# A change to a kernel

A Trainium2 kernel in Tile. Each change is traced through the code before it is run; then its result is given, and at the end why.

## The inputs

From the reference program:

~~~python
D_MODEL = 1024
BATCH = 1
SEQ = 256
DEPTH = 2
HEAD_DIM = 64
ROT_DIM = HEAD_DIM // 4
ROPE_THETA = 500000.0
DIL_GROUPS = ((128, 1), (512, 4), (2048, 16))
HEADS_PER_DIL_GROUP = 2
N_HEADS_A = len(DIL_GROUPS) * HEADS_PER_DIL_GROUP
N_HEADS_B = 6
N_HEADS_M = 4
MOBA_BLOCK = 256
MOBA_TOPK = 3
MOBA_Q_CHUNK = 32
N_MEM = 256
D_FF = 4 * D_MODEL
N_BRANCH = 3
WIDTH_A = N_HEADS_A * HEAD_DIM
WIDTH_A_OUT = HEADS_PER_DIL_GROUP * HEAD_DIM
WIDTH_B = N_HEADS_B * HEAD_DIM
WIDTH_M = N_HEADS_M * HEAD_DIM
D_IN = 3 * WIDTH_A + 3 * WIDTH_B + WIDTH_M + N_BRANCH * D_MODEL
RMS_EPS = 1e-6
NEG_INF = -1e30
DEPTH_2 = 1
GRID_W = 64
CTX_LEN = 256
MLA_HEADS = 8
QK_NOPE = 128
QK_ROPE = 64
V_DIM = 128
Q_LORA = 384
KV_LORA = 256
ROPE_BASE = 10000.0
ROPE_PAIRS = QK_ROPE // 4
Q_BLOCK = 128
ATTN_SCALE = (QK_NOPE + QK_ROPE) ** -0.5
MLA_WIDTH = MLA_HEADS * V_DIM
ML_HEADS = 4
ML_INNER = 1024
ML_HEAD_DIM = ML_INNER // ML_HEADS
QKV_BLOCK = 4
QKV_NBLK = ML_INNER // QKV_BLOCK
def setup_inputs(seed=0):
    out = dict(first_inputs(seed))
    for name, value in second_inputs(seed + 1).items():
        if name != "x":
            out[name + "_2"] = value
    return out
def setup_inputs(seed=0):
    import zlib
    import numpy as np
    out = dict(_drawn_inputs(seed))
    spreads = {}
    factors = {'norm_mix': 2.823,
     'norm_mem': 8.0,
     'ctx_2': 3.395,
     'b_mod_2': 3.679,
     'norm1_2': 8.0,
     'q_norm_2': 8.0,
     'w_uq_2': 3.277,
     'kv_norm_2': 8.0,
     'conv_b_2': 8.0,
     'w_gate_2': 2.681,
     'ml_norm_2': 47.966,
     'ml_skip_2': 8.0,
     'norm2_2': 8.0,
     'final_norm_2': 7.953}
    for name, (base, spread) in spreads.items():
        noise = np.random.default_rng([zlib.crc32(name.encode()), seed]).standard_normal(out[name].shape)
        drawn = base * np.exp(spread * noise) if base else spread * noise
        out[name] = jnp.asarray(drawn.astype(out[name].dtype))
    for name, factor in factors.items():
        out[name] = (out[name] * factor).astype(out[name].dtype)
    return out
~~~

## The kernel

This version passes the check below. Parts that the changes do not touch are left out, as marked.

~~~python
from contextlib import ExitStack
import numpy as np
import concourse.bass as bass
import concourse.tile as tile
from concourse import mybir
from concourse._compat import with_exitstack
FT = mybir.dt.float32
FR = mybir.dt.float32r
AF = mybir.ActivationFunctionType
OP = mybir.AluOpType
AX = mybir.AxisListType
PSUM = bass.MemoryType.PSUM
NEG = -1e30
EPS = 1e-6
PIECE = 512
WR = 4
WH = 4
FA = 3.0
FM = 2.0
# ... lines 20 to 26 stand in the diff
HR = 40
HK = 20
KE = {2: (0, 2), 3: (2, 4)}
HQ = 20
LP = (2, 1, 2)
E1 = 3
NP = (2, 6)
NL = 3
MS = 2
LAST = (4, 2, 1, 1)
HP = 40
MR = 8
SH0 = 0.0
SH1 = (0.34, 0.34, 0.34)
SH2 = 0.34
SH3 = 0.2
NG = 1
FX = (2.0, 5.0, 1.0, 4.0)
FL = 2.0
FG = 1.0
FRO = (3.0, 4.0)
FS = (4.0, 0.4, 0.8, 3.0, 1.0)
def shape_constants():
    f = np.float32
    P = 128
    cols, parts = {}, []
    n = 0
    def add(name, a):
        nonlocal n
        a = np.asarray(a, f).reshape(P, -1)
        cols[name] = (n, n + a.shape[1])
        n += a.shape[1]
        parts.append(a)
    q = np.arange(256)[:, None]
    k = np.arange(256)[None, :]
    cau = q >= k
    dil = np.stack([cau & (q - k <= 128), cau & ((q - k) % 4 == 0), cau & ((q - k) % 16 == 0)], 1)
    inv = (1.0 / (f(500000.0) ** (np.arange(0, 16, 2, dtype=f) / f(16)))).astype(f)
    ang = np.arange(256, dtype=f)[:, None] * inv[None]
    inv2 = (f(10000.0) ** (-np.arange(16, dtype=f) / f(16))).astype(f)
    C = np.zeros((64, 256), f)
    S = np.zeros((64, 256), f)
    for h, pos in enumerate((np.repeat(np.arange(4, dtype=f), 64), np.tile(np.arange(64, dtype=f), 4))):
        a = (pos[:, None] * inv2).astype(f).T
        for half in range(2):
            r = slice(h * 32 + half * 16, h * 32 + half * 16 + 16)
            C[r] = np.cos(a)
            S[r] = np.sin(a) * (-1 if half == 0 else 1)
    i = np.arange(P)
    add("ident", np.eye(P))
    add("ones", np.ones((P, P)))
    add("iota", np.tile(np.arange(32) + 1, (P, 1)))
    add("quad", i[:, None] // 32 == np.arange(4)[None])
    add("bdm", i[:, None] // 4 == np.arange(32)[None])
    add("gsum", (i[:, None] % 32) == np.arange(16)[None])
    split = [n]
    add("C2", np.concatenate([C, C]))
    add("S2", np.concatenate([S, S]))
    add("trif", i[:, None] <= i[None])
    add("trib", i[:, None] >= i[None])
    add("mskf", np.where(i[None] <= i[:, None], 0, NEG))
    add("mskb", np.where(i[None] >= i[:, None], 0, NEG))
    split.append(n)
    add("cos", np.cos(ang).reshape(2, P, 8).transpose(1, 0, 2))
    add("sin", np.sin(ang).reshape(2, P, 8).transpose(1, 0, 2))
    add("dil0", np.where(dil[:P, :, :P], 0, NEG))
    add("dil1", np.where(dil[P:], 0, NEG))
    add("cau0", np.where(cau[:P, :P], 0, NEG))
    add("cau1", np.where(cau[P:], 0, NEG))
    return np.ascontiguousarray(np.concatenate(parts, 1)), cols, split
def feat(v):
    v = np.asarray(v, np.float32).reshape(-1)
    return v.reshape(-1, 128).T
def vec_layout():
    sizes = [("g_mix", 16), ("g_mem", 16), ("g_mlp", 16), ("g_fin", 8), ("c", 8), ("cc", 8), ("b_mod", 48),
             ("n1", 8), ("qn", 3), ("kvn", 2), ("cw", 40), ("cb", 8), ("mln", 8), ("mls", 8), ("n2", 8),
             ("fn", 8), ("bg", 16), ("wq4", 32), ("wk4", 32), ("wv4", 32), ("wrt", 128), ("wgt", 24 * 64), ("wqr", 128)]
    cols, n = {}, 0
    for k, s in sizes:
        cols[k] = (n, n + s)
# ... lines 107 to 194 left out
def fused_kernel(ctx: ExitStack, tc: tile.TileContext, I, out):
# ... lines 196 to 202 left out
    wrp = ctx.enter_context(tc.tile_pool(name="wrp", bufs=WR, reuse_waits="tile"))
# ... lines 204 to 251 left out
        t = wrp.tile([128, 2048], FT, tag="wr", name="wr")
# ... lines 253 to 360 left out
        with tc.high_priority(offset=HR):
# ... lines 362 to 368 left out
        with tc.high_priority(offset=HB):
# ... lines 370 to 396 left out
        wkm = wrp.tile([128, 2048], FT, tag="wr", name="wr").rearrange("p (k n) -> p k n", k=8)
# ... lines 398 to 675 left out
        for pre, (S, T), after in units + [(None, (None, None), None)]:
# ... lines 677 to 799 left out
    def modulated(src, rb, sc, sh, tp, emit, eng=None):
# ... lines 801 to 861 left out
        split_x(rope2(kp, tp), *kpe)
        yield None
        o = fl_tile("p6")
        yield from w_stationary(load_w(I["w_in2"][6]), xs, o)
        for k in range(2):
            split_x(o[:, k * 256:(k + 1) * 256], qh[:, 1 + k], ql[:, 1 + k], vc("qn", 1 + k))
            t = tp.tile([128, 256], FT, tag="sq", name="sq", bufs=2)
            A.square(t, o[:, k * 256:(k + 1) * 256])
            V.tensor_tensor(ss, ss, t, op=OP.add)
        yield None
        rqb = tp.tile([128, 256], FT, tag="rb", name="rqb", bufs=2)
        turns = []
        def turn(src, d):
            heads_apart(rope2(src, tp)[:, None, :], d[:, None])
        for c in (2, 0, 1):
            w = load_w(I["w_uq"][c])
            os_ = []
            ob = None if c in QF else wk_tile("uq")
            for hf in range(2):
                o = ob[:, hf * 512:hf * 512 + 512] if ob is not None else fl_tile("uq")
                yield from w_stationary(w[:, :, hf * 256:(hf + 1) * 256], (qh, ql), o)
                os_.append(o)
                if c == 2 and hf == 0:
                    rq = rstd_cols(ss, 384, "q")
                elif c == 2:
                    bcast_rows(rq, rqb)
                elif turns:
                    turn(*turns.pop(0))
            for hf, o in enumerate(os_):
                b = c * 4 + hf * 2
                if c < 2:
                    V.tensor_tensor(qn[b // 2], pair(o), both(rqb), op=OP.mult)
                else:
                    qs = tp.tile([128, 2, 256], FT, tag="qs", name="qs", bufs=2)
                    V.tensor_tensor(qs, pair(o), both(rqb), op=OP.mult)
                    turns += [(qs[:, m], qp[b - 8 + m]) for m in range(2)]
            yield None
    def gate_weights(wg, tp):
        V.memset(wg, 0.0)
        w = tp.tile([128, nv - nvw], FT, tag="yh", name="wgt")
        nc.sync.dma_start(out=w, in_=I["vecs"][:, nvw:])
        t = w[:, :1536].rearrange("p (f k c) -> p f k c", f=24, k=4)
        for i, n in enumerate(("wq4", "wk4", "wv4")):
            u = t[:, i * 8:(i + 1) * 8]
            G.tensor_tensor(u, u, vc(n, 0, 32).rearrange("p (f k) -> p f k", k=4)[:, :, :, None].to_broadcast(
                [128, 8, 4, 16]), op=OP.mult)
            yield
        for i in (0, 2):
            V.tensor_reduce(wg[:, 8 * (i // 2):8 * (i // 2) + 8, 0:16], t[:, i * 8:(i + 1) * 8].rearrange(
                "p f k c -> p f c k"), axis=AX.X, op=OP.add)
            yield
        u = w[:, 1536:].rearrange("p (f i k) -> p f i k", f=8, i=4)
        V.tensor_tensor(u, u, vc("wk4", 0, 32).rearrange("p (f k) -> p f k", k=4)[:, :, None, :].to_broadcast(
            [128, 8, 4, 4]), op=OP.mult)
        V.tensor_reduce(vc("wq4", 0, 32).rearrange("p (f i) -> p f i", i=4), u, axis=AX.X, op=OP.add)
        yield
        s = t[:, 0:8, 0]
        V.tensor_reduce(s, t[:, 8:16].rearrange("p f k c -> p f c k"), axis=AX.X, op=OP.add)
        V.tensor_tensor(s, s, wg[:, 0:8, 0:16], op=OP.add)
        V.tensor_scalar(wg[:, 0:8, 0:16], s, 0.5, None, op0=OP.mult)
    def ml_features(xs, xc, kT, vex, gp, wg, tp, before=()):
        xm = tp.tile([128, 8, 260], FT, tag="xm", name="xm")
        V.memset(xm[:, :, 0:2], 0.0)
        V.memset(xm[:, :, 258:260], 0.0)
        def conv(j):
            for k in (2 * j, 2 * j + 1):
                pre = tp.tile([128, 256], FT, tag="pre", name="pre", bufs=2)
                A.activation(pre, xm[:, k, 0:256], AF.Identity, scale=vc("cw", k), bias=vc("cb", k))
                for w in range(1, 5):
                    V.scalar_tensor_tensor(pre, xm[:, k, w:w + 256], vc("cw", w * 8 + k), pre, op0=OP.mult,
                                           op1=OP.add)
                th = tp.tile([128, 256], FT, tag="cth", name="cth", bufs=2)
                A.activation(th, pre, AF.Tanh, scale=0.5)
                V.scalar_tensor_tensor(xc[:, k], th, 1.0, pre, op0=OP.add, op1=OP.mult)
        for j in range(4):
            o = fl_tile("xm")
            yield from w_stationary(load_w(I["w_in2"][j]), xs, o)
            A.copy(xm[:, 2 * j:2 * j + 2, 2:258], pair(o))
            if CV[j] is not None:
                conv(CV[j])
# ... lines 942 to 948 stand in the diff
            return b
        def per_token(o, n, src, f):
            for j in range(2):
                b = diagonal(n, f, j)
                for t in range(2):
                    c0 = t * 256 + j * 128
                    mm(o[:, c0:c0 + 128], src[:, f + j, t * 128:(t + 1) * 128], b, j == 0 and t == 0, True)
        def per_feature(o, n, f):
            for j in range(2):
                mm(o[:, j * 256:(j + 1) * 256], diagonal(n, f, j), xc[:, f + j], j == 0, True)
        def tokens(o):
            return o[:, 0:512].rearrange("p (t n) -> p t n", t=2)
        def products(f):
            o = acc_tile("bd")
            per_token(o, "wv4", xm[:, :, 2:258], f)
            with tc.high_priority(offset=HQ):
                V.tensor_copy(vex[:, :, f // 2], tokens(o))
            o = fl_tile("bd")
            per_feature(o, "wq4", f)
            with tc.high_priority(offset=HQ):
                A.activation(kT[:, f:f + 2], pair(o), AF.Copy, scale=1.0 / 64)
            for j in range(2):
                for i, rhs in enumerate((xc[:, f + j], xm[:, f + j, 2:258])):
                    g = 2 * j + i
                    mm(og[32 * g:32 * g + 32, 0:256], wg[:, i * 8 + f + j], rhs, f == 0, f == 6)
        drain(before)
        for f in (0, 2, 4, 6):
            products(f)
            if CV[4 + f // 2] is not None:
                conv(CV[4 + f // 2])
            yield 2.6
            yield None
        A.copy(gp[-1], og[:, 0:256])
    def gates_per_token(gp, gt):
        ps = acc_tile("gtm")
        for t in range(2):
            mm(ps[:, t * 16:(t + 1) * 16], gp[:, t * 128:(t + 1) * 128], cv("gsum"), t == 0, True)
        V.tensor_tensor(gt[:, :, 0:8], ps[:, 0:32].rearrange("p (t c) -> p t c", t=2)[:, :, 0:8],
                        vc("bg", 0, 8)[:, None, :].to_broadcast([128, 2, 8]), op=OP.add)
        for t in range(2):
            V.tensor_tensor(gt[:, 1 - t, 8:16], ps[:, t * 16 + 8:t * 16 + 16], vc("bg", 8, 8), op=OP.add)
    def log_gates(gt, gc, tp):
        g4 = gt.rearrange("p t (d i h) -> p t d i h", d=2, i=2)
        fv, iv = g4[:, :, :, 1, :], g4[:, :, :, 0, :]
        lf = tp.tile([128, 2, 2, 4], FT, tag="lf", name="lf")
        mn = tp.tile([128, 2, 2, 4], FT, tag="mn", name="mn")
        A.activation(lf, fv, AF.Abs)
        A.activation(lf, lf, AF.Exp, scale=-1.0)
        A.activation(lf, lf, AF.Ln, bias=1.0)
        V.tensor_scalar(mn, fv, 0.0, None, op0=OP.min)
        V.tensor_tensor(lf, mn, lf, op=OP.subtract)
        yield 0.3
        yield None
        ps = acc_tile("cum")
        cum = ps[:, 0:16].rearrange("p (t d h) -> p t d h", t=2, d=2)
        mm(cum[:, :, 0], cv("trif"), lf[:, :, 0], True, True)
        mm(cum[:, :, 1], cv("trib"), lf[:, :, 1], False, True)
        mm(ps[:, 16:32], ones, lf.rearrange("p t d h -> p (t d h)"), False, True)
        V.tensor_copy(gc[:, 1:3], ps[:, 0:32].rearrange("p (x t c) -> p x t c", x=2, t=2))
        V.tensor_tensor(gc[:, 0].rearrange("p t (d h) -> p t d h", d=2), iv,
                        gc[:, 1].rearrange("p t (d h) -> p t d h", d=2), op=OP.subtract)
        yield 0.5
    def rows(gc, t):
        ar = wk_tile("arow")
        for j in range(8):
            p = (t, 1 - t)[j // 4]
            across(ar[:, j * 128:(j + 1) * 128], gc[:, 0, p, j:j + 1], j % 4 == 0)
        return ar.rearrange("p (j s) -> p j s", j=8)
    def context_rows(gc, ca):
        ps = wk_tile("amax")
        PE.transpose(ps[0:16, 0:128], gc[:, 0].rearrange("p t j -> p (t j)"), ident)
        am = sm.tile([16, 1], FT, tag="amax", name="amax", bufs=1)
        V.tensor_reduce(am, ps[0:16, 0:128], axis=AX.X, op=OP.max)
        yield 0.2
        yield None
        mm(ps[:, 512:528], am.to_broadcast([16, 128]), ident[0:16, 0:16], True, True)
        V.tensor_copy(gc[:, 3], ps[:, 512:528].rearrange("p (t j) -> p t j", t=2))
        for t in range(2):
            ar = rows(gc, t)
            first, second = slice(4 * t, 4 * t + 4), slice(4 - 4 * t, 8 - 4 * t)
# ... lines 1029 to 1204 left out
                    V.tensor_scalar(p[:, i], p[:, i], den[:, i:i + 1], None, op0=OP.mult)
                return p
            def T(p):
                if t == 0:
                    PT[j] = tp.tile([128, 2, 4, 256], FT, tag="PTl", name="PTl", bufs=PTL)
                w = wk_tile("ptl")
                for i in range(2):
                    for kt in range(4):
                        c0 = (i * 4 + kt) * 128
                        PE.transpose(w[:, c0:c0 + 128], p[:, i, kt * 128:(kt + 1) * 128], ident)
                A.copy(PT[j][:, :, :, ts_], w.rearrange("p (i k n) -> p i k n", i=2, k=4))
            return S, T
        def pv(j):
            F.need(gens[j])
            o = acc_tile("pvl")
            for i in range(2):
                for kt in range(4):
                    mm(o[:, i * 256:(i + 1) * 256], vt[kt // 2][j][:, kt % 2, i * 128:(i + 1) * 128], PT[j][:, i, kt],
                       i == 0 and kt == 0, kt == 3)
            u, sl = tg[j], slice(2 * j, 2 * j + 2)
            V.scalar_tensor_tensor(u, u, 1.0, pair(o), op0=OP.add, op1=OP.mult)
            V.scalar_tensor_tensor(u, m2[:, :, j * 256:(j + 1) * 256], 0.5, u, op0=OP.mult, op1=OP.add)
            split_x(u, ys[0][:, sl], ys[1][:, sl], 0.5)
        pend, post = None, None
        for n in range(9):
            S, T = unit(n // 2, n % 2) if n < 8 else (None, None)
            p = S() if S else None
            F.fill(FM)
            if post is not None:
                pv(post)
                post = None
            if pend:
                pend[0](pend[1])
                if n % 2 == 0:
                    post = n // 2 - 1
            pend = (T, p)
        F.fill(1e9)
        yield
        pv(post)
    x2p = pool(ctx, "x2p")
    b2 = ctx.enter_context(ExitStack())
    bp = pool(b2, "bp")
    kn, vt, qn, qp = [[], []], [[], []], [], []
    for j in range(4):
        kn[0].append(bp.tile([128, 2, 256], FT, name=f"kn0{j}"))
        vt[0].append(bp.tile([128, 2, 256], FT, name=f"vt0{j}"))
    kpe = [[bp.tile([128, 256], FR, name="kpe0" + n) for n in "hl"]]
    ch = x2p.tile([128, 8, 256], FR, tag="xc", name="ch")
    cl = x2p.tile([128, 8, 256], FR, tag="hm", name="cl")
    with tc.tile_pool(name="mp1", bufs=1, reuse_waits="tile") as mp:
        src = mp.tile([128, 8, 256], FT, name="ctxT")
        nc.sync.dma_start(out=src, in_=I["ctxT"])
        def context():
            yield
            ssum = mp.tile([128, 256], FT, name="ssc")
            square_sum(src, 8, ssum, mp)
            yield
            yield
            rcc = rstd_cols(ssum, 1024, "in", fl_tile)
            yield
            rbc = mp.tile([128, 256], FT, name="rbc")
            bcast_rows(rcc, rbc, fl_tile)
            yield from modulated(src, rbc, sc1[:, 1], modT[:, 1, 0:8], mp, into(ch, cl))
        def side():
            rg = mod_rows(8, 24, (0,), mp)
            for _ in context():
                yield
                next(rg, None)
                next(rg, None)
                yield
            yield from rg
        sg = side()
        dn = mlp(1, mp, (sg, 2), dn)
        drain(sg)
        V.tensor_tensor(modT[:, 0, 16:48], macc[:, 0, 16:48], vc("b_mod", 16, 32), op=OP.add)
        V.scalar_tensor_tensor(sc1[:, 2], modT[:, 0, 32:40], 1.0, vc("n2", 0, 8), op0=OP.add, op1=OP.mult)
    b1.close()
    hh = x2p.tile([128, 8, 256], FR, tag="hh", name="hh")
    hl = x2p.tile([128, 8, 256], FR, tag="hl", name="hl")
    xs = (hh, hl)
# ... lines 1285 to 1290 stand in the diff
    gp = [mx_.tile([128, 256], FT, tag="gp", name="gp0")]
    gt = [mx_.tile([128, 2, 16], FT, name=f"gt{s}") for s in range(2)]
    yst = ctx.enter_context(ExitStack())
    yp = pool(yst, "yp", "right")
    wg = yp.tile([128, 16, 32], FT, tag="yl", name="wg")
    with ExitStack() as es:
        fp = pool(es, "b2c")
        xcc = fp.tile([128, 8, 256], FT, name="xcc")
        def ctx_path():
            yield from in_turn(ml_features((ch, cl), xcc, kTc, vex[0], gp, wg, fp, gw),
                               keys_values(0, (ch, cl), kn[0], vt[0], kpe[0], fp))
        share[0] = SH1[0]
        gw = gate_weights(wg, yp)
        cg = F.add(ctx_path())
        s1 = fp.tile([128, 256], FT, name="s1")
        s2 = fp.tile([128, 256], FT, name="s2")
        for k in updated(dn):
            for s_, sc, eng in ((s1, 1.0, G), (s2, vc("g_fin", k), V)):
                d = s_ if k == 0 else fp.tile([128, 256], FT, tag="sqf", name="sq", bufs=3)
                A.activation(d, xT[:, k], AF.Square, scale=sc)
                if k:
                    eng.tensor_tensor(s_, s_, d, op=OP.add)
            F.fill(FX[2])
        share[0] = SH1[1]
        scg = fp.tile([128, 8], FT, name="scg")
        V.tensor_tensor(scg, sc1[:, 0], vc("g_fin", 0, 8), op=OP.mult)
        F.fill(FX[0])
        r1 = rstd_cols(s1, 1024, "fin")
        ps = acc_tile("ps_s2")
        for t in range(2):
            mm(ps[:, t:t + 1], s2[:, t * 128:(t + 1) * 128], ones[:, 0:1], t == 0, True)
        r2 = fp.tile([128, 2], FT, name="r2")
        V.scalar_tensor_tensor(r2, ps[:, 0:2], 1.0 / 1024, r1, op0=OP.mult, op1=OP.mult)
        V.tensor_tensor(r2, r2, r1, op=OP.mult)
        V.tensor_scalar(r2, r2, EPS, None, op0=OP.add)
        G.tensor_tensor(r2, r2, mhalf[:, 0:2], op=OP.pow)
        V.tensor_tensor(r2, r2, r1, op=OP.mult)
        F.fill(FX[1])
        rb2 = fp.tile([128, 256], FT, name="rb2")
        bcast_rows(r2, rb2)
        rb1 = fp.tile([128, 256], FT, name="rb1")
        bcast_rows(r1, rb1)
        for _ in modulated(xT, rb2, scg, modT[:, 0, 0:8], fp, into(hh, hl)):
            F.fill(FX[3])
            next(gw, None)
            next(gw, None)
        share[0] = SH1[2]
        F.need(cg)
        sh2 = modT[:, 0, 24:32]
        ss = per.tile([128, 8], FT, name="ssh")
        lb0 = per.tile([128, 16], FT, name="lb0")
        lb_ps = fl_tile("lb0")
        sw = fp.tile([128, 8, 16], FT, name="sw")
        V.tensor_tensor(sw, vc("wrt", 0, 128).rearrange("p (k e) -> p k e", k=8),
                        sh2[:, :, None].to_broadcast([128, 8, 16]), op=OP.mult)
        sws = fp.tile([128, 16], FT, name="sws")
        V.tensor_reduce(sws, sw.rearrange("p k e -> p e k"), axis=AX.X, op=OP.add)
        mm(lb_ps[:, 0:16], ones, sws, True, True)
        V.tensor_copy(lb0, lb_ps[:, 0:16])
        for k in range(8):
            A.activation(xT[:, k], xT[:, k], AF.Copy, scale=vc("g_fin", k))
            G.tensor_tensor(xT[:, k], xT[:, k], rb1, op=OP.mult)
    xc = x2p.tile([128, 8, 256], FT, tag="xc", name="xc")
    hm = x2p.tile([128, 2, 1024], FT, tag="hm", name="hm")
    tzg = [yp.tile([128, 8, 256], FT, tag=n, name="t" + n) for n in ("yh", "yl")]
    with ExitStack() as es:
        qp_ = pool(es, "b2q")
        kT = qp_.tile([128, 8, 256], FT, name="kT")
        ca = qp_.tile([128, 8, 256], FT, name="ca")
        share[0] = SH2
        gates = [tanh_pair(7 + 8 * i + j, xs, tzg[i][:, 2 * j:2 * j + 2]) for j in range(4) for i in range(2)]
        with ExitStack() as e2:
            mlf = ml_features(xs, xc, kT, vex[1], gp, wg, pool(e2, "b2f"))
            def context_gates():
                gates_per_token(gp[0], gt[0])
                gp.append(mx_.tile([128, 256], FT, tag="gp", name="gp1"))
                yield from log_gates(gt[0], gc[0], mx_)
                for _ in range(NL):
                    yield None
                yield from context_rows(gc[0], ca)
# ... lines 1371 to 1376 left out
        lg = log_gates(gt[1], gc[1], mx_)
# ... lines 1378 to 1393 left out
        tp = pool(es, "b2k")
# ... lines 1395 to 1400 left out
    slots = ([("yp.yh",), ("yp.yl",)] + [(f"ew1.e{i}",) for i in range(E1)] +
             [("ew2.h0", "ew2.h4"), ("ew2.h1", "ew2.h5"), ("ew2.h6",), ("ew2.h2", "ew2.h8"), ("cst.cbuf2", "ew2.h9"),
              ("ew2.h3", "ew2.h10"), ("xsr.0",), ("ew2.h11", "xsr.1"), ("x2p.xc",), ("x2p.hm",)] + [("wrp.wr",)] * WR +
             [("whl.whi",), ("whl.wlo",), ("once.hl",), ("once.xT",)])
    again = [s for s in slots if not any(p.startswith(("xsr", "once")) for p in s)]
    held = {}
# ... lines 1407 to 1542 left out
    above = rt.tile([16, 1], FT, name="above")
# ... lines 1544 to 1547 left out
    V.tensor_tensor_scan(wkv, one, eq, above, op0=OP.mult, op1=OP.add)
    V.tensor_tensor(eq, wkv, eq, op=OP.mult)
    V.tensor_tensor(pre, gt, eq, op=OP.add)
    ps = acc_tile("slot")
    for t in range(2):
        PE.transpose(ps[:, t * 16:(t + 1) * 16], pre[:, t * 128:(t + 1) * 128], ident[0:16, 0:16])
    slot = ps[:, 0:32].rearrange("p (t e) -> p t e", t=2)
# ... lines 1555 to 1715 left out
~~~

## The check

Each version is built for the chip and then run in the instruction-level simulator with its race detector on. The run must end, and the outputs must be finite and agree with the reference within bounds. A version can fail by a data race, a semaphore race, a deadlock, NaN or inf, wrong values, a read of memory that it has not written, or a refusal by the build. The simulator fills memory that was never written with NaN and refuses most reads of bytes that still belong to an earlier tile. Tile gives a tile its slot at its first write; tiles of one tag take their slots in the order in which the code first writes them, while other ready work may be reordered; a deadlock over slots is found when the kernel is built. The race detector takes semaphore waits and drains, with what follows from them, as order. Queue order serves between TensorE's matmuls and transposes, except in the row-tile case below; on another engine it does not order a compute instruction's write after an earlier compute instruction's read, whatever the distance. It also counts as data races, when nothing orders them, two engines on one PSUM bank and 32-partition quadrant, reads included; two matmuls from different row tiles of one tiling mode into one bank and quadrant; and two Pool instructions in which different Q7 cores both read or both write the same 16 partitions, the cores being counted from each operand's start partition. A wait on an engine's compute instruction covers its earlier compute instructions. Most reads of SBUF or PSUM bytes last written under another tensor's name are refused, padding included.

## Change 1, to the kernel above

~~~diff
--- before.py
+++ after.py
@@ -20,7 +20,6 @@
 PTB = 1
 PTL = 1
 CV = (None, None, 0, 1, 2, 3, None, None)
-BD = 4
 QF = (2, 1)
 AB = 0
 HB = 20
@@ -942,7 +941,9 @@
             yield None
         og = acc_tile("gt")
         def diagonal(n, f, j):
-            b = tp.tile([128, 128], FT, tag="bd", name="bd", bufs=BD)
+            if (n, f + j) in blocks:
+                return blocks[n, f + j]
+            b = blocks[n, f + j] = bds[:, len(blocks)]
             G.tensor_tensor(b.rearrange("p (n k) -> p n k", k=4),
                             vc(n, (f + j) * 4, 4)[:, None, :].to_broadcast([128, 32, 4]),
                             cv("bdm")[:, :, None].to_broadcast([128, 32, 4]), op=OP.mult)
@@ -1285,6 +1286,8 @@
     mlx = ctx.enter_context(ExitStack())
     mlx2 = ctx.enter_context(ExitStack())
     mx_ = pool(mlx2, "mlx")
+    blocks = {}
+    bds = mx_.tile([128, 16, 128], FT, name="bds")
     kTc = mx_.tile([128, 8, 256], FT, name="kTc")
     vex = [mx_.tile([128, 2, 4, 256], FT, name=f"vex{s}") for s in range(2)]
     gc = [mx_.tile([128, 4, 2, 8], FT, name=f"gc{s}") for s in range(2)]
~~~

### Trace

1. The diff, hunk by hunk.
   - Hunk 1 deletes the constant `BD = 4`.
   - Hunk 2, in `diagonal(n, f, j)`, replaces a rotating tile (tag `bd`, 4 slots of [128,128] FT in the caller's `tp`) with a lookup in `blocks`. On a miss it takes `bds[:, len(blocks)]` and runs the same `G.tensor_tensor`; on a hit it emits nothing.
   - Hunk 3 creates the dictionary `blocks` and the tile `bds`, [128,16,128] FT, in pool `mlx`. No PSUM bank or hand-written semaphore is touched.

2. Names. The printed use of `BD` was the deleted tile line; any use in the omitted lines cannot be seen. `blocks` and `bds` are locals of `fused_kernel`, bound before `F.add(ctx_path())`. `ml_features` is a generator run only after that, so the closure finds both bound.

3. Does the index stay within 16? In `b = blocks[n, f + j] = bds[:, len(blocks)]` Python evaluates the right side first, so the first miss takes index 0.
   - First trip, f=0: `per_token(o, "wv4", ...)` makes (wv4,0) and (wv4,1) at 0 and 1; `per_feature(o, "wq4", f)` makes (wq4,0) and (wq4,1) at 2 and 3.
   - Middle trip, f=4: indices 8 to 11.
   - Last trip, f=6: wv4 6 and 7 at 12 and 13, wq4 6 and 7 at 14 and 15.
   - Total 2 x 8 = 16, the size of the middle dim. The second call hits on every key.

4. Shapes. `bds[:, i]` is [128,128] with unit step, 512 bytes per partition, starting at partition 0. `b.rearrange("p (n k) -> p n k", k=4)` gives [128,32,4], equal to the two broadcast inputs. GpSimd writes SBUF, which is legal. In `per_token` the block is the moving operand with 128 columns; in `per_feature` it is the stationary operand of 128 columns. Same dtype and layout as the old tile.

5. Are cached values still right for the second `ml_features`? Only if `wv4` and `wq4` are final at the first miss and unchanged until the second call. `gate_weights` does overwrite `wq4`: `V.tensor_reduce(vc("wq4", 0, 32)...)`. A block cached before that line would be stale. The context call passes `gw` as `before`, and `drain(before)` stands ahead of `for f in (0, 2, 4, 6)`, so the reduce is emitted before the first miss. Any `next(gw, None)` call that comes after that drain finds the generator exhausted. No printed line writes `wv4`, nor `wq4` after the reduce. The blocks depend on n, f and j only, not on `src`, `xc` or `tp`, and the key names all three. Context and latent passes therefore want identical matrices.

6. Are all bytes written before they are read? Every miss writes the full 128x128 block, zeros included through `bdm`, before `diagonal` returns it to `mm`. On a hit the write was emitted during the context pass: `F.need(cg)` completes that path before `mlf` is created. The name stays `bds` throughout.

7. Ordering. Old rotation made Pool wait for the matmuls of the block four earlier. That wait goes, and nothing needs it: no block is written twice. The write-to-matmul dependency lies inside tile `bds` and is tracked by Tile. Pool writing block 4 while TensorE reads block 0 touches disjoint bytes. All Pool operands start at partition 0, so each Q7 core keeps its own 16 partitions.

8. Lifetime. Could `bds` be freed early? The old tiles lived in `b2c` and `b2f`; `mlx` opens before both and holds `kTc`, `vex` and `gc`. `gp1` and `log_gates(gt[1], gc[1], mx_)` still allocate from it after the `b2f` pool was made. The second pass is thus inside its life.

9. Slots and deadlock. `bds` has its own default tag and one allocation, so no later tile waits on it within the pool. Four-slot rotation waits only disappear. On Pool, the second pass loses 16 multiplies; neighbouring instructions keep their tracked dependencies.

10. Space. `bds` costs 16 x 128 x 4 = 8192 bytes per partition; the removed tag gave back 4 x 512 = 2048 in `b2c` and in `b2f`. Net growth is 6144 bytes there, and 8192 in later phases while `mlx` is open. The Trainium skill's page on SBUF puts usable space near 208 KiB per partition. Most pool sizes are in omitted lines, so no total can be formed; a refusal is possible but no printed line shows one.

11. Weighing. The riskiest new access is the second pass reading `wq4` blocks cached in the first; `drain(before)` ahead of `products` closes it, as the overwrite of `wq4` precedes the first miss. Bounds, first writes and ordering close as well. The remaining risk is the 6 to 8 KiB of SBUF growth. The forecast is a pass.

Verdict before the run: it passes the check (chance of passing: 70 in 100).

### Result

The version passed the check.

## Why change 1 passed

A near version deadlocked:

~~~text
DeadlockException: Deadlock detected!
Tile bd_9513 (needed by I-9514, InstTensorTensor from kernel.py::947) is waiting for a slot of tag 'bd' (without tag= or offset=, a tile's tag is its name) of pool 'mlx' (bufs=1); all of that tag's slots are held by bd_9509.
Tile wr_9986 (needed by I-9987, InstDMACopy from kernel.py::254) is waiting for a slot of tag 'wr' (without tag= or offset=, a tile's tag is its name) of pool 'wrp' (bufs=4); all of that tag's slots are held by wr_9708, wr_9782, wr_9842, wr_9908.
If the tiles on a line above must be live at the same time, raise bufs= for their tag or give some of them another tag.
  line 1714, in kernel: with tile.TileContext(nc) as tc:
~~~

From that version to this one:

~~~diff
--- before.py
+++ after.py
@@ -944,5 +944,5 @@
             if (n, f + j) in blocks:
                 return blocks[n, f + j]
-            b = blocks[n, f + j] = mx_.tile([128, 128], FT, name="bd")
+            b = blocks[n, f + j] = bds[:, len(blocks)]
             G.tensor_tensor(b.rearrange("p (n k) -> p n k", k=4),
                             vc(n, (f + j) * 4, 4)[:, None, :].to_broadcast([128, 32, 4]),
@@ -1288,4 +1288,5 @@
     mx_ = pool(mlx2, "mlx")
     blocks = {}
+    bds = mx_.tile([128, 16, 128], FT, name="bds")
     kTc = mx_.tile([128, 8, 256], FT, name="kTc")
     vex = [mx_.tile([128, 2, 4, 256], FT, name=f"vex{s}") for s in range(2)]
~~~

The change keeps 16 generated blocks alive from the context pass to the second `ml_features`. The likeliest place to break was their storage: every cached block must stay live, so each needs bytes of its own. `bds = mx_.tile([128, 16, 128], FT, name="bds")` supplies them as one tile, and `bds[:, len(blocks)]` hands out indices 0 to 15, one per pair of two names and eight features.

The near version asked for `mx_.tile([128, 128], FT, name="bd")` at each miss. By the message, a tile without `tag=` takes its name as tag, and `mlx` has `bufs=1`. All the blocks thus shared one slot. Tile `bd_9513` waited for the slot held by `bd_9509`, which cannot be released while the second pass still has to read that cached block. The `wr` line is likely a consequence: weight loads queue behind work that is stuck. The rule comes from the message, and the language of one tag sharing `bufs` slots agrees.

The values hold because `drain(before)` precedes `products`, so `gate_weights` has rewritten `wq4` before the first block is built.

On a chip. No chip run of this version is shown, and a pass in the simulator leaves that open.

The trace in hindsight. Steps 3 and 9 decide it: 16 distinct indices in one allocation. The recount agrees: 4 trips of 4 misses give 16, and 16 x 128 x 4 is 8192 bytes against 2048 removed, a net 6144. Step 9 says that `bds` has its own tag and a single allocation, which is the very point on which the near version failed. Steps 2 and 10 rested partly on left-out lines (other uses of `BD`, the pool sizes); the pass settles both for the build. Step 5 looked only at printed writers of `wv4` and `wq4`; the pass leaves no sign of another.

To carry over. When rotating tiles become a cache read by a later pass, count the tiles that must be live together against the slots of their tag, and check that the cached inputs are final before the first fill.
